# Retention, gated convolution and feed-forward layers over 1024 tokens

A Trainium2 kernel in Tile, and a series of changes to it. Each change is traced through the code, then its result is given.

The kernel runs a retention layer, a gated convolution layer and their feed-forward layers on 1024 tokens of width 1024, and ends with a normalised output. Each float32 operand of the large products is split into a high and a low part, and `mm3` makes three matmuls of the parts into a PSUM bank. Most large products use a seven-product block scheme: `down` walks `seq` over products 1, 5, 6, 3, 7, 4, 2, keeps running sums in the bank groups "A" and "B", and adds them, scaled by `gate`, into the tiles of `H`. Work of neighbouring stages is queued in `hooks` and popped between matmul groups. All tiles come from tagged pools, and the scheduler orders engines and DMAs with semaphores that it derives from the accesses to each tile.

## The inputs

The reference program's inputs, by name, type and shape:

~~~text
x: float32 [1, 1024, 1024]
c: float32 [1, 1024]
ctx: float32 [1, 256, 1024]
c_ctx: float32 [1024]
ada_w: float32 [2, 1024, 6144]
ada_b: float32 [2, 6144]
norm_mix: float32 [2, 1024]
norm_ffn: float32 [2, 1024]
ret_w_qkvg: float32 [1, 1024, 6144]
ret_w_o: float32 [1, 2048, 1024]
conv_w_in: float32 [1, 1024, 3072]
conv_w: float32 [1, 3, 1024]
conv_w_out: float32 [1, 1024, 1024]
ffn_w1: float32 [2, 1024, 2816]
ffn_w3: float32 [2, 1024, 2816]
ffn_w2: float32 [2, 2816, 1024]
final_norm: float32 [1024]
~~~

## The kernel

This version passes the check below. Parts that the changes do not touch are left out, as marked.

~~~python
from collections import deque
from contextlib import ExitStack
import numpy as np
import concourse.bass as bass
import concourse.tile as tile
from concourse import mybir
from concourse._compat import with_exitstack
from concourse.masks import make_identity
F32 = mybir.dt.float32
F32R = mybir.dt.float32r
I32 = mybir.dt.int32
AF = mybir.ActivationFunctionType
ALU = mybir.AluOpType
P = 128
D = 1024
T = 1024
CTX = 256
TB = 512
NTB = T // TB
KT = D // P
HEADS = 4
DK = 256
DV = 512
NCH = T // P
NCX = CTX // P
FH = 2816
FT = FH // P
EPS = 1e-6
OT = HEADS * DV // P
ADA = ((0, 2), (0, 4), (0, 3), (0, 5), (1, 1), (1, 0), (1, 2), (1, 4), (1, 3), (1, 5))
C_ADAB = 0
C_NMIX = 96
C_NFFN = 112
C_FIN = 128
C_CONV = 136
N_COLS = 160
N_UNITS = 38
N_EXTRA = 6
N_TILES = 12
W_AHEAD = 8
G_AHEAD = 3
ADA_EARLY = 42
@with_exitstack
def hybrid_kernel(ctx: ExitStack, tc: tile.TileContext, a: dict):
    nc = tc.nc
    const = ctx.enter_context(tc.tile_pool(name="const", bufs=1))
    up = ctx.enter_context(tc.tile_pool(name="up", bufs=N_UNITS))
    tp = ctx.enter_context(tc.tile_pool(name="tp", bufs=N_TILES))
    sm = ctx.enter_context(tc.tile_pool(name="sm", bufs=4))
    dr = ctx.enter_context(tc.tile_pool(name="dr", bufs=1, space=bass.MemoryType.DRAM))
    pp = ctx.enter_context(
        tc.tile_pool(name="pp", bufs=8, space=bass.MemoryType.PSUM, reuse_waits="tile")
    )
    def unit():
        return up.tile([P, 2, 512], F32R, tag="u", name="u")
    def raw():
        return up.tile([P, 1024], F32, tag="u", name="raw")
    def ttile():
        return tp.tile([P, 512], F32, tag="t", name="tt")
    first_phase = ExitStack()
    extra = {"e": first_phase.enter_context(tc.tile_pool(name="ep", bufs=N_EXTRA))}
    def raw2():
        return extra["e"].tile([P, 1024], F32, tag="e", name="raw2")
    def next_phase():
        first_phase.close()
        extra["l"] = ctx.enter_context(tc.tile_pool(name="lp", bufs=2 * N_EXTRA))
    def ttile2():
        return extra["l"].tile([P, 512], F32, tag="l", name="t2")
    def bank():
        return pp.tile([P, 512], F32, tag="p", name="ps")
    cols = const.tile([P, N_COLS], F32, name="cols")
    nc.sync.dma_start(cols, a["cols"])
    cc = const.tile([P, KT, 2], F32, name="cc")
    nc.sync.dma_start(cc, a["cc"])
    sc = const.tile([P, KT, 2], F32, name="sc")
    nc.scalar.activation(sc, cc, AF.Silu)
    ident = const.tile([P, P], F32, name="ident")
    make_identity(nc, ident)
    ones = const.tile([P, P], F32, name="ones")
    nc.vector.memset(ones, 1.0)
    hooks = deque()
    def nothing():
        pass
    def unit_done(n=1):
        for _ in range(n):
            if hooks:
                work = hooks.popleft()
                work()
                if work is nothing:
                    return
    def flush():
        while hooks:
            hooks.popleft()()
    def split(dst_hi, dst_lo, src, eng=None):
        nc.scalar.copy(dst_hi, src)
        (eng or nc.vector).tensor_sub(dst_lo, src, dst_hi.bitcast(F32))
    def mm3(ps, w_hi, w_lo, x_hi, x_lo, first, last, group=True):
        kw = {} if group else {"skip_group_check": True}
        nc.tensor.matmul(ps, w_hi, x_lo, start=first, stop=False, **kw)
        nc.tensor.matmul(ps, w_lo, x_hi, start=False, stop=False, **kw)
        nc.tensor.matmul(ps, w_hi, x_hi, start=False, stop=last, **kw)
    def rsqrt(dst, v, n):
        s = sm.tile([P, 8], I32, tag="rs_i", name="rs_i")
# ... lines 104 to 109 left out
        for _ in range(3):
            u = sm.tile([P, 8], F32, tag="rs_u", name="rs_u")
# ... lines 112 to 118 left out
    def to_scale(s, gain):
        nc.vector.scalar_tensor_tensor(s, s, 1.0, gain, op0=ALU.add, op1=ALU.mult)
    def ada_raw(b):
        out = []
        for half in range(2):
            r = raw()
            nc.sync.dma_start(r, a["ada_w"][b, :, half * 1024 : (half + 1) * 1024])
            out += [r[:, k * 256 : (k + 1) * 256] for k in range(4)]
        return out
    mods = {k: const.tile([P, KT], F32, name=f"ada_{k[0]}_{k[1]}") for k in ADA}
    gains = {(0, 4): C_NFFN, (1, 1): C_NMIX + 8, (1, 4): C_NFFN + 8}
    c_row = const.tile([P, D], F32, name="c_row")
# ... lines 131 to 140 left out
    def ada_start():
        nc.sync.dma_start(c_row, a["c_row"].to_broadcast([P, D]))
        nc.scalar.activation(c_row, c_row, AF.Silu)
        ada_load(0)
        ada_load(1)
    def ada_next():
# ... lines 147 to 153 left out
        if ct == 0:
            ada_sums[i, n] = sm.tile([P, 2, KT], F32, tag="ada", name="ada")
# ... lines 156 to 169 left out
    def until(ready):
        while not ready():
            hooks.popleft()()
    def urgent(work):
        hooks.extendleft(reversed(work))
    def ada_both(i, chunk, mid=nothing):
# ... lines 176 to 194 left out
        out = const.tile([P, KT, 2], F32, name=f"adab_{i}_{chunk}")
# ... lines 196 to 200 left out
        return out
    def sq_add(acc, h, first, n=512, eng=nc.vector):
        if first:
            nc.scalar.activation(acc[:, :n], h, AF.Square)
        else:
            s = ttile()
            nc.scalar.activation(s[:, :n], h, AF.Square)
            eng.tensor_tensor(acc[:, :n], acc[:, :n], s[:, :n], op=ALU.add)
    def rstd(acc, nb, ps):
        for j in range(nb):
            nc.tensor.matmul(
                ps[:, j : j + 1], acc[:, j * P : (j + 1) * P], ones[:, 0:1],
                start=True, stop=True,
            )
        v = sm.tile([P, 8], F32, tag="rs_v", name="rs_v")
        nc.vector.tensor_scalar(
            v[:, :nb], ps[:, :nb], 1.0 / D, EPS, op0=ALU.mult, op1=ALU.add
        )
        y = sm.tile([P, 8], F32, tag="rs_y", name="rs_y")
        rsqrt(y[:, :nb], v[:, :nb], nb)
        return y
    def rstd_diag(acc, n):
        nb = n // P
        y = rstd(acc, nb, bank())
# ... lines 225 to 230 left out
    def spread(dg, n):
        rb = bank()
        nc.tensor.matmul(rb[:, :n], ones, dg[:, :n], start=True, stop=True)
        return rb
    def modulated(dst_hi, dst_lo, h, s, sh, rb, n, eng=None):
        nc.vector.scalar_tensor_tensor(
            h, h, s, rb[:, :n], op0=ALU.mult, op1=ALU.mult
# ... lines 238 to 246 left out
    def load_raw(src, nk, alloc=raw):
        out = []
        for j in range(2):
            r = alloc()
            nc.sync.dma_start(r[:, : nk * P], src[:, j * nk * P : (j + 1) * nk * P])
            out.append(r)
        return out
# ... lines 254 to 277 left out
    def load_pair(src, nk):
        out = {}
        for step in pair_steps(out, src, nk):
            step()
        return out
    def grouped(steps, n):
        def run(i):
            for step in steps[i : i + n]:
                step()
        return [lambda i=i: run(i) for i in range(0, len(steps), n)]
    def product(xs, w, nk, tb, j):
        ps = bank()
        for kt in range(nk):
            x = xs[kt, tb]
            mm3(ps, *w[kt, j], x[:, 0], x[:, 1], kt == 0, kt == nk - 1)
        return ps
    def linear(xs, nk, blocks, order, pops):
        ws = {}
        def weights(n):
            if n < len(blocks) and n not in ws:
                src = blocks[n][0]
                ws[n] = src if isinstance(src, dict) else load_pair(src, nk)
# ... lines 300 to 308 left out
    def in_parts(src):
        u = unit()
        split(u[:, 0], u[:, 1], src)
        return u
    S_X = {1: (0, 0), 2: (1, 0), 3: (1, 1)}
    S_ALL = range(1, 8)
    S_AHEAD = 4
    def x_parts(xc, n, kt, t):
        u = unit()
        split(u[:, 0], u[:, 1], t)
        xc[n][kt] = u
    def x_sums(xc, b, kt):
        x11, x12, x21, x22 = (b[kt + 4 * i, j] for i in range(2) for j in range(2))
        def step(n, dst, p, q):
            nc.vector.tensor_sub(dst, p, q)
            x_parts(xc, n, kt, dst)
        def seven():
            nc.vector.tensor_sub(x21, x21, x12)
            step(7, x12, x12, x11)
# ... lines 328 to 332 left out
        }
    def winograd(xc, blocks, tail, alloc=raw, order=(0, 1), also=nothing):
        seq = [(0, 2), (0, 1)]
        for p in range(len(blocks)):
# ... lines 337 to 339 left out
        def load(p, j):
            if p < len(blocks):
                r = alloc()
                nc.sync.dma_start(r, blocks[p][0][:, j * 1024 : (j + 1) * 1024])
                raws[p] = [*raws.get(p, ()), r[:, :512], r[:, 512:]]
# ... lines 345 to 365 left out
        def loads():
            load(0, 0)
            load(0, 1)
        ahead = [loads] + [lambda i=i: weight(i) for i in range(S_AHEAD)]
        return ahead, lambda: winograd_products(xc, blocks, tail, seq, ws, weight, order, also)
    def winograd_products(xc, blocks, tail, seq, ws, weight, order, also):
        banks, m = {}, {}
        for i, (p, n) in enumerate(seq):
# ... lines 374 to 409 left out
    def spilled(name, *counts, shape=(P, 512)):
        if not counts:
            return dr.tile(list(shape), F32, name=name)
        return [spilled(f"{name}_{i}", *counts[1:], shape=shape) for i in range(counts[0])]
# ... lines 414 to 422 left out
    def piece(src):
        out = []
        for e in range(2):
            r = raw2()
            nc.sync.dma_start(r, src[:, e * 1024 : (e + 1) * 1024])
            out += [r[:, :512], r[:, 512:]]
        return out
# ... lines 430 to 442 left out
    def ctx_load(n):
        if n < 2 * len(ctx_blocks):
            c_raws[n] = piece(ctx_blocks[n // 2][n % 2])
    def ctx_weight(b, kt):
        if b < len(ctx_blocks):
            c_ws[b, kt] = in_parts(c_raws[2 * b + kt // 4][kt % 4])
# ... lines 449 to 472 left out
    def load_x(tb):
        for kt in range(KT):
            nc.sync.dma_start(xt[kt, tb], a["xT"][kt, tb])
    def x_hooks(tb):
        box = {}
        def sq(k2):
            if k2 == 0:
                box["acc"] = ttile()
            for kt in (2 * k2, 2 * k2 + 1):
                sq_add(box["acc"], xt[kt, tb], kt == 0, TB, nc.gpsimd)
        def diag():
            box["dg"] = rstd_diag(box["acc"], TB)
# ... lines 485 to 498 left out
    def x_operand(n, kt):
        if n in S_X:
            i, j = S_X[n]
            x_parts(xc, n, kt, xt[kt + 4 * i, j])
            return
        if kt not in x_made:
            x_made[kt] = x_sums(xc, xt, kt)
        x_made[kt][n]()
    def operand_hooks(n):
        return [lambda kt=kt: x_operand(n, kt) for kt in range(4)]
    kdec = const.tile([P, HEADS, NCH + NCX, 2], F32, name="kdec")
    nc.scalar.dma_start(kdec, a["kdec"])
    odec = const.tile([P, HEADS, 2], F32, name="odec")
# ... lines 512 to 518 left out
    ss = [sm.tile([P, NCH], F32, name=f"ss{h}", bufs=1) for h in range(HEADS)]
    ys = [sm.tile([P, NCH], F32, name=f"ys{h}", bufs=1) for h in range(HEADS)]
    def chunk(n, d):
        return NCH + n if n < NCX else (n - NCX if d == 0 else NCH + NCX - 1 - n)
    def get(key, src):
        if key not in loaded:
            t = ttile2() if key[0] in roomy else ttile()
            nc.sync.dma_start(t, src)
            loaded[key] = t
    def load_update(h, n, d):
        c = chunk(n, d)
        get(("k", h, c // 2, d), k_d[h][c // 2])
        get(("v", h, c), v_d[h][c])
    def load_read(h, n, d):
        c = chunk(n, d)
        for m in range(2):
            get(("q", h, c // 4, m), q_d[h][m][c // 4])
        if d == 0:
            get(("s", h, c // 4), s_d[h][c // 4])
            get(("v", h, c), v_d[h][c])
    def value(h, c):
        if (h, c) not in vs:
            v = loaded["v", h, c]
            t = unit()
            nc.scalar.copy(t[:, 0], v)
            nc.gpsimd.tensor_sub(t[:, 1], v, t[:, 0].bitcast(F32))
            vs[h, c] = t
    def prepare_update(h, n, d):
# ... lines 547 to 550 left out
        t = pool.tile([P, 2, DK], F32R, tag=tag, name="kh")
# ... lines 552 to 557 left out
    def prepare_read(h, n, d):
        if d == 0:
            value(h, chunk(n, d))
    def prepare_queries(h, n, d):
# ... lines 562 to 568 left out
        if d == 0 and (h, c // 4) not in sh:
            t = unit()
            split(t[:, 0], t[:, 1], loaded["s", h, c // 4])
            sh[h, c // 4] = t
    def update(h, n, d):
        c = chunk(n, d)
        if n == 0:
            st[d] = [bank(), bank()]
        v, k = vs[h, c], kh[h, n, d]
        for m in range(2):
            mm3(
                st[d][m], k[:, 0, m * P : (m + 1) * P], k[:, 1, m * P : (m + 1) * P],
                v[:, 0], v[:, 1], n == 0, True, n == 0,
            )
        if n >= NCX - 1:
            f = float(np.exp((n - NCX + 1) * P * lg[h][d]))
            s_hl[d] = []
            for m in range(2):
                s = unit()
                nc.scalar.activation(s[:, 0], st[d][m], AF.Copy, scale=f)
                nc.vector.scalar_tensor_tensor(
                    s[:, 1], st[d][m], f, s[:, 0].bitcast(F32),
                    op0=ALU.mult, op1=ALU.subtract,
                )
                s_hl[d].append(s)
# ... lines 594 to 616 left out
    def rms(h):
        vv = sm.tile([P, 8], F32, tag="rs_v", name="rs_v")
        nc.vector.tensor_scalar(vv, ss[h], 1.0 / DV, EPS, op0=ALU.mult, op1=ALU.add)
        rsqrt(ys[h], vv, NCH)
    def gate(h, c):
        if c < NCH:
            gt = ttile()
            nc.sync.dma_start(gt, g_d[h][c])
            gates[h, c] = gt
# ... lines 626 to 639 left out
    def o_finish():
        while o_late:
            o_late.pop()()
# ... lines 643 to 651 left out
        def part(*k):
            return o_parts[p, *k, c4 // 2]
        def store(dst, src):
            if c4 % 2:
                nc.gpsimd.dma_start(dst[:, c4 - 1 : c4 + 1].rearrange("p c x -> p (c x)"), src)
# ... lines 657 to 681 left out
    def ahead(i, on_read, on_update, d):
        if i < len(seq):
            if seq[i][0] is not None:
                on_read(*seq[i][0], d)
            for u in seq[i][1]:
                on_update(*u, d)
    roomy = ["v", "k"]
    def start():
        for i in range(3):
            for d in range(2):
                ahead(i, load_read, load_update, d)
        for d in range(2):
            ahead(0, prepare_read, prepare_update, d)
        roomy.remove("k")
    def no_update(h, n, d):
        pass
# ... lines 698 to 729 left out
    T_ORDER = (2, 1, 5, 6, 7, 4, 3)
    T_PIECE = {2: ("12",), 1: ("11",), 5: ("21", "22")}
    def by_tokens(blocks):
        seq = [(p, n) for p in range(len(blocks)) for n in T_ORDER]
        raws, ws = {}, {}
        def load_piece(p, name):
            raws[p, name] = piece(blocks[p][0][int(name[0]) - 1, int(name[1]) - 1])
        def load(i):
            if i < len(seq):
                p, n = seq[i]
                for name in T_PIECE.get(n, ()):
                    load_piece(p, name)
            if 2 <= i < len(seq) + 2 and seq[i - 2][1] == 6:
                load_piece(seq[i - 2][0], "12")
        def weight(i, kt):
            if i < len(seq):
                p, n = seq[i]
                wa, wb, wc, wd = (
                    raws[p, k][kt] if (p, k) in raws else None for k in ("11", "12", "21", "22")
                )
                src = {1: wa, 2: wb, 3: wb, 4: wd, 5: wc, 6: wc}.get(n)
                if n == 5:
                    nc.vector.tensor_add(wc, wc, wd)
                elif n == 6:
                    nc.vector.tensor_sub(wc, wc, wa)
                elif n == 7:
                    src = ttile()
                    nc.vector.tensor_sub(src, wd, wc)
                elif n == 3:
                    nc.vector.tensor_sub(wb, wb, wc)
                ws[i, kt] = in_parts(src)
        def loads():
            load(0)
            load(1)
        ahead = [loads] + [lambda kt=kt: weight(0, kt) for kt in range(4)]
        return ahead, lambda at={}: by_tokens_products(blocks, seq, ws, load, weight, at)
    def by_tokens_products(blocks, seq, ws, load, weight, at):
        banks, m = {}, {}
        for i, (p, n) in enumerate(seq):
            if i in at:
                at[i]()
            load(i + 2)
            until(lambda: len(xc[n]) == 4 and len(ws) >= 4)
            consume = blocks[p][1]
            w = [ws.pop((i, kt)) for kt in range(4)]
            for t in range(4):
                weight(i + 1, t)
                first = n in (1, 2, 5)
                where = {2: "b", 5: "c", 3: "c"}.get(n, "a"), t
                if first:
                    banks[where] = bank()
                ps = banks[where]
                for kt in range(4):
                    x = xc[n][kt][:, :, t * P : (t + 1) * P]
                    mm3(
                        ps, x[:, 0], x[:, 1], w[kt][:, 0], w[kt][:, 1],
                        first and kt == 0, kt == 3, False,
                    )
                if n in (2, 6, 7):
                    m[n, t] = ttile()
                    nc.scalar.copy(m[n, t], ps)
                if n in (1, 3):
                    r = m.pop((2 if n == 1 else 6, t))
                    nc.vector.tensor_add(r, r, ps)
                    consume(0, t if n == 1 else 4 + t, r, True)
                if n == 7:
                    r = m.pop((7, t))
                    nc.vector.tensor_add(r, r, banks["c", t])
                    consume(1, 4 + t, r, True)
                if n == 4:
                    consume(1, t, ps, False)
                unit_done()
                if t % 2:
                    blocks[p][2]()
    def turned(h, c0, k2):
        ps = bank()
        for e in range(2):
            for m in range(2):
                o = e * DK + m * P
                nc.tensor.transpose(ps[:, o : o + P], k2[m][:, e * P : (e + 1) * P], ident)
        t = ttile()
        nc.scalar.copy(t, ps)
        nc.scalar.dma_start(k_d[h][c0 // 2], t)
    def scores(h, tb, qs, ks):
        ps = bank()
        for c in range(4):
            o = c * P
            for m in range(2):
# ... lines 818 to 820 left out
                )
        t = ttile()
        nc.vector.tensor_tensor(
            t.rearrange("p (c i) -> p c i", c=4), ps.rearrange("p (c i) -> p c i", c=4),
            mask[:, h].unsqueeze(1).to_broadcast([P, 4, P]), op=ALU.mult,
        )
        nc.scalar.dma_start(s_d[h][tb], t)
    rope = {}
    def load_rope():
        rope["t"] = [raw(), raw()]
        for e in range(2):
            nc.scalar.dma_start(rope["t"][e], a["rope"][:, e])
        mask_t = ttile()
        nc.scalar.dma_start(mask_t, a["mask"])
        rope["mask"] = mask_t.rearrange("p (h i) -> p h i", h=HEADS)
    def rotary(alloc, done):
        early = {}
        def consume(j, tb, ps, own):
            if tb not in early:
                early[tb] = ps
                return
            cos, sin = (r[:, tb * TB : (tb + 1) * TB] for r in rope["t"])
            x = early.pop(tb)
            first, other = (sin, cos) if j == 0 else (cos, sin)
            r, c = alloc(), ttile()
            out = [r[:, :TB], r[:, TB:]]
            nc.gpsimd.tensor_tensor(out[0], x, first, op=ALU.mult)
            nc.gpsimd.tensor_tensor(x, x, other, op=ALU.mult)
            nc.vector.tensor_tensor(c, ps, sin if j else cos, op=ALU.mult)
            nc.vector.tensor_tensor(out[1], ps, cos if j else sin, op=ALU.mult)
            def sums():
                if j:
                    nc.vector.tensor_sub(out[0], out[0], c)
                else:
                    nc.vector.tensor_sub(out[0], c, out[0])
                nc.vector.tensor_add(out[1], out[1], x)
                done(tb, out)
            urgent([nothing, sums])
# ... lines 859 to 861 left out
        def queries(tb, out):
            qs[tb] = out
            for m in range(2):
                nc.scalar.dma_start(q_d[h][m][tb], out[m])
        def keys(tb, ks):
            def both():
                for e in range(2):
                    turned(h, tb * 4 + e * 2, [k[:, e * 2 * P : (e + 1) * 2 * P] for k in ks])
            hooks.extend([lambda: scores(h, tb, qs[tb], ks), both])
# ... lines 871 to 874 left out
    def valued(p):
        def consume(j, c, ps, own):
            t = ps
            if not own:
                t = ttile()
                nc.scalar.copy(t, ps)
            nc.scalar.dma_start(v_d[2 * p + j][c], t)
        return consume
    def gated(p):
        def consume(j, c, ps, own):
            t = ps if own else ttile()
            nc.scalar.activation(t, ps, AF.Silu)
            nc.scalar.dma_start(g_d[2 * p + j][c], t)
        return consume
# ... lines 889 to 892 left out
    hooks.extend(operand_hooks(1) + mod1)
    for n in T_ORDER[2:]:
        hooks.extend(operand_hooks(n))
    v_ahead, v_products = by_tokens(
        [(a["w_v"][p], valued(p), ada_next if p else nothing) for p in range(2)]
    )
    qk_ahead, qk_products = winograd(
        xc, [x for h in range(HEADS) for x in head_blocks(h)], (S_AHEAD + 1, lambda: urgent(g_ahead)), raw2
    )
    g_ahead, g_products = by_tokens([(a["w_g"][p], gated(p), ada_next) for p in range(2)])
    last = 2 * len(T_ORDER) - 1
    def close():
        next_phase()
        start()
    ctx_layer(v_ahead)
    hooks.append(ada_start)
    v_products({last - 1: load_rope, last: lambda: urgent(qk_ahead)})
    mask = rope["mask"]
    qk_products()
    rope.clear()
    g_products({last: close})
    H = {}
    D_OUT = {1: (0, 0), 5: (1, 1), 6: (0, 1), 3: (0, 1), 7: (1, 1), 2: (0, 0), 4: (1, 0)}
    D_AHEAD = 3
    TOKENS = slice(0, TB)
    LATER = slice(0, TB // 2), slice(TB // 2, TB)
    D_LOADS = 3
    def down(src, nh, w, gate, residual, order, consume, then=(), last=False):
        seq = [(n, i) for n in (1, 5, 6, 3, 7, 4, 2) for i in range(nh)]
        wr, ws, xl, xs, accs = {}, {}, {}, {}, {}
        def w_load(k, half):
            if k not in wr:
                wr[k] = raw()
            c = slice(half * 512, (half + 1) * 512)
            nc.sync.dma_start(wr[k][:, c], w[k][:, c])
        loaded = [0]
        def x_loads(end, must=False):
            while loaded[0] < min(end, len(seq)):
                m = loaded[0]
                if src(*seq[m]) is None:
                    if not must:
                        return
                    until(lambda: src(*seq[m]) is not None)
                xl[m] = ttile()
                dst, x = xl[m], src(*seq[m])
                if len(x.shape) == 3:
                    dst = dst.rearrange("p (c t) -> p c t", c=4)
                nc.sync.dma_start(dst, x)
                loaded[0] += 1
        def operands(m):
            x_loads(m + 1, True)
            x_loads(m + 1 + D_LOADS)
            if m >= len(seq):
                return
            n, i = seq[m]
            xs[m] = in_parts(xl.pop(m))
            wa, wc = wr[i][:, :512], wr[i][:, 512:]
            if n != 1:
                wb, wd = wr[nh + i][:, :512], wr[nh + i][:, 512:]
            if n == 5:
                nc.vector.tensor_add(wc, wc, wd)
            elif n == 6:
                nc.vector.tensor_sub(wc, wc, wa)
            if n in (3, 7):
                t = ttile()
                nc.vector.tensor_sub(t, wb if n == 3 else wd, wc)
            else:
                t = wa if n == 1 else {5: wc, 6: wc, 2: wb, 4: wd}[n]
            ws[m] = in_parts(t)
        def load_h(n):
            j, r = D_OUT[n]
            for kt in range(4 * j, 4 * j + 4):
                H[kt, order[r]] = ttile() if n == 1 else ttile2()
                nc.sync.dma_start(H[kt, order[r]], residual(kt, order[r]))
        def norm_steps(tb):
            box = {}
            def diag():
                box["dg"] = rstd_diag(accs[tb], TB)
            def bank_of(i, step):
                if i == 0:
                    box["rb"] = spread(box["dg"], TB)
                step(box["rb"])
            return [diag, nothing] + [lambda i=i, f=f: bank_of(i, f) for i, f in enumerate(consume(tb))]
        def complete(kt, tb, t):
            h = H[kt, tb]
            if tb not in accs:
                accs[tb] = ttile()
                nc.scalar.activation(accs[tb], h, AF.Square)
            else:
                sq_add(accs[tb][:, t], h[:, t], False, t.stop - t.start)
            if not last:
                nc.scalar.dma_start(h_d[kt][tb], h)
        ahead = [lambda i=i: w_load(i, 0) for i in range(nh)]
        ahead[3:3] = [lambda: x_loads(D_LOADS)]
        ahead += [lambda m=m: operands(m) for m in range(D_AHEAD)]
        def step(ps, c, w, x, t, first, end):
            k = slice(c * P, (c + 1) * P)
            mm3(ps[:, t], w[:, 0, k], w[:, 1, k], x[:, 0, t], x[:, 1, t], first, end, False)
        def run():
            banks, kept = {}, []
            def finished(n, c, ps, t):
                j, r = D_OUT[n]
                kt, tb = 4 * j + c, order[r]
                h, ps = H[kt, tb][:, t], ps[:, t]
                nc.vector.scalar_tensor_tensor(
                    h, ps, gate[:, kt : kt + 1], h, op0=ALU.mult, op1=ALU.add
                )
                if n in (3, 7, 2, 4):
                    complete(kt, tb, t)
                if last and n in (2, 4):
                    result_tile(kt, t)
            for m, (n, i) in enumerate(seq):
                which = "A" if n in (1, 6, 7, 4) else "B"
                if i == 0:
                    if n in (1, 5, 6, 7):
                        load_h({1: 1, 5: 5, 6: 6, 7: 4}[n])
                    if n == 5:
                        until(lambda: src(2, nh - 1) is not None)
                    if n in (1, 5, 2):
                        banks[which] = [bank() for _ in range(4)]
                    if n == 4:
                        hooks.extend(then[:1])
                        hooks.extend(norm_steps(order[1]))
                        hooks.extend(then[1:])
                    if n == 2 and last:
                        hooks.extend(
                            lambda kt=kt: result_turn(kt, LATER[0]) for kt in range(4, KT)
                        )
                if n == 1:
                    w_load(i, 1)
                    w_load(nh + i, 1)
                if n == 6:
                    w_load(nh + i, 0)
                until(lambda: m in ws)
                operands(m + D_AHEAD)
                w, x = ws.pop(m), xs.pop(m)
                t = TOKENS
                if last and n == 2:
                    kept.append((w, x))
                    t = LATER[0]
                for c in range(4):
                    step(banks[which][c], c, w, x, t, n in (1, 5, 2) and i == 0, i == nh - 1)
                if i == nh - 1:
                    for c in range(4):
                        finished(n, c, banks[which][c], t)
                unit_done(2 if n in (1, 2, 4) or nh == 4 else 1)
            if last:
                flush()
                acc = accs[order[0]]
                for c in range(4):
                    ps = bank()
                    for i, (w, x) in enumerate(kept):
                        step(ps, c, w, x, LATER[1], i == 0, i == nh - 1)
                    finished(2, c, ps, LATER[1])
                    if c == 0:
                        for kt in range(4):
                            result_turn(kt, LATER[0])
                        y = result_norm(acc, LATER[0])
                    if c == 1:
                        result_end(y, LATER[0])
                        for kt in range(4, KT):
                            result_turn(kt, LATER[1])
                    if c > 1:
                        result_turn(c - 2, LATER[1])
                y = result_norm(acc, LATER[1])
                for c in (2, 3):
                    result_turn(c, LATER[1])
                result_end(y, LATER[1])
            else:
                hooks.extend(norm_steps(order[0]))
        return ahead, run
    def h_of(kt, tb):
        return h_d[kt][tb]
    def x_steps(n_pairs):
        parts, have = {}, set()
        def put(n, pr, t):
            (nc.scalar if n < 4 else nc.gpsimd).dma_start(x_d[n - 1][pr], t)
            have.add((n, pr))
        def take(pr, i, j, t):
            parts[pr, i, j] = t
            if (i, j) != (0, 1):
                put({(0, 0): 1, (1, 0): 2, (1, 1): 3}[i, j], pr, t)
            if all((pr, i, j) in parts for i in range(2) for j in range(2)):
                x11, x12, x21, x22 = (parts.pop((pr, i, j)) for i in range(2) for j in range(2))
                t2, t4 = [], []
                def one():
                    nc.vector.tensor_sub(x12, x12, x11)
                    put(5, pr, x12)
                    t2.append(ttile2())
                    nc.vector.tensor_sub(t2[0], x22, x12)
                    put(6, pr, t2[0])
                def two():
                    nc.vector.tensor_sub(x11, t2[0], x11)
                    put(7, pr, x11)
                    t4.append(ttile2())
                    nc.vector.tensor_sub(t4[0], x21, t2[0])
                    put(4, pr, t4[0])
                hooks.extend([nothing] * (4 if pr == 0 else 0) + [one, two])
        return take, lambda n, pr: x_d[n - 1][pr] if (n, pr) in have else None
    def modulator(xs, s, sh):
        def one(kt, tb, rb):
            x = unit()
            modulated(
                x[:, 0], x[:, 1], H[kt, tb], s[:, kt : kt + 1], sh[:, kt : kt + 1], rb, TB,
                nc.vector,
            )
            xs[kt, tb] = x
        return lambda tb: [lambda rb, kt=kt: one(kt, tb, rb) for kt in range(KT)]
    def up_layer(xs, w_plain, blocks, n_plain, tail, order, also=nothing):
        tiles = {(kt, r): H[kt, tb] for kt in range(KT) for r, tb in enumerate(order)}
        xc = {n: {} for n in S_ALL}
        sums = [x_sums(xc, tiles, kt) for kt in range(4)]
        ahead, products = winograd(
            xc, blocks[n_plain:], (7, lambda: hooks.extend(tail)), raw, order, also
        )
        hooks.extend(ahead[:3])
# ... lines 1109 to 1111 left out
        plain = [(w_plain, blocks[0][1])] + blocks[1:n_plain]
        linear(xs, KT, plain, order, 4)
        for n, (i, j) in S_X.items():
            xc[n].update({kt: xs[kt + 4 * i, order[j]] for kt in range(4)})
        products()
        flush()
    def ffn(i, xs, w_plain, consume, order, then=(), last=False):
        sv = {}
        take, src = x_steps(FT // 2)
        def pair(pr):
            def act(j, tb, ps, own):
                t = ps if own else ttile()
                nc.scalar.activation(t, ps, AF.Silu)
                sv[pr, j, tb] = t
            def mul(j, tb, ps, own):
                t = sv.pop((pr, j, tb))
                nc.vector.tensor_tensor(t, t, ps, op=ALU.mult)
                take(pr, j, order.index(tb), t)
            return [(a["w1"][i, pr], act), (a["w3"][i, pr], mul)]
        count = iter(range(10**6))
        def also():
            n = next(count)
            if i == 0 and n == 12:
                ada_load(ADA_EARLY)
                ada_load(ADA_EARLY + 1)
            elif n > 12 and n % 3 == 0:
                ada_next()
        ahead, run = down(
            src, FT // 2, a["w2"][i], mods[i, 5], h_of, order, consume, then, last
        )
        blocks = [x for pr in range(FT // 2) for x in pair(pr)]
        up_layer(xs, w_plain, blocks, 2, grouped(ahead, 3), order, also)
        run()
    def result(tb):
        def one(kt, rb):
            t = ttile()
            nc.vector.scalar_tensor_tensor(
                t, H[kt, tb], cols[:, C_FIN + kt : C_FIN + kt + 1], rb,
                op0=ALU.mult, op1=ALU.mult,
            )
            nc.sync.dma_start(a["outT"][kt * P : (kt + 1) * P], t)
        return [lambda rb, kt=kt: one(kt, rb) for kt in range(KT)]
    r_banks = {}
    half = KT // 2
    def result_turn(kt, t):
        for tt in range(t.start // P, t.stop // P):
            k = tt, kt // half
            if k not in r_banks:
                r_banks[k] = bank()
            o = kt % half * P
            nc.tensor.transpose(
                r_banks[k][:, o : o + P], H[kt, 1][:, tt * P : (tt + 1) * P], ident
            )
    def result_tile(kt, t):
        h = H[kt, 1][:, t]
        nc.scalar.activation(h, h, AF.Copy, scale=cols[:, C_FIN + kt : C_FIN + kt + 1])
    def result_norm(acc, t):
        return rstd(acc[:, t], (t.stop - t.start) // P, bank())
    def result_end(y, t):
        t0 = t.start // P
        for e in (1, 0):
            for tt in range(t0, t.stop // P):
                r = ttile()
                ps, f = r_banks.pop((tt, e)), y[:, tt - t0 : tt - t0 + 1]
                if tt % 2:
                    nc.scalar.activation(r, ps, AF.Copy, scale=f)
                else:
                    nc.vector.tensor_scalar(r, ps, f, None, op0=ALU.mult)
                nc.sync.dma_start(a["out"][tt * P : (tt + 1) * P, e * 512 : (e + 1) * 512], r)
    o_ready = set()
    def o_src(n, i):
        p, b = i // 4, i % 4
        k, tb = S_X.get(n, (0 if n == 5 else 1, 0))
        if 2 * p + k not in o_ready:
            return None
        src = og_d[2 * p + k][tb] if n in S_X else os_d[{5: 0, 6: 1, 7: 2, 4: 3}[n]][p]
        return src[:, :, b * P : (b + 1) * P]
    fx, w_plain = {}, {}
    o_ahead, o_run = down(
        o_src, OT // 2, a["w_o"], mods[0, 2], lambda kt, tb: a["xT"][kt, tb], (0, 1),
        modulator(fx, mods[0, 4], mods[0, 3]),
        grouped(pair_steps(w_plain, a["w1"][0, 0], KT), 2),
    )
    for i, (r, _) in enumerate(seq):
        for d in range(2):
            ahead(i, read, update, d)
            ahead(i + 1, prepare_read, prepare_update, d)
            ahead(i + 2, prepare_queries, no_update, d)
            ahead(i + 3, load_read, load_update, d)
            unit_done(2 if i > 2 * NCH else 1)
            if i == len(seq) - W_AHEAD and d == 0:
                hooks.extend(grouped(o_ahead, 4))
        if r is not None and r[1] == steps - 1:
            h = r[0]
            rms(h)
            for c in range(G_AHEAD):
                gate(h, c)
            hooks.append(nothing)
            hooks.extend(lambda h=h, c=c: finish(h, c) for c in range(NCH))
            hooks.extend([o_finish, lambda h=h: o_ready.add(h)])
    o_run()
    xs, w_conv = {}, {}
# ... lines 1214 to 1217 left out
    def conv_tap(k, ft):
        o = C_CONV + k * 8 + ft
        return cols[:, o : o + 1]
    cx = {}
    def conv_blocks(pr):
        def gates_c(j, tb, ps, own):
            t = ps
            if not own:
                t = ttile()
                nc.scalar.copy(t, ps)
            cx[pr, j, tb] = t
        def gated_x(j, tb, ps, own):
            t = cx[pr, j, tb]
            nc.vector.tensor_tensor(t, t, ps, op=ALU.mult)
        held = []
        def conv(j, tb, ps, own):
            if (j, tb) == (0, 0):
                held.append(ps)
                return
            if held:
                conv_one(0, 0, held.pop())
            conv_one(j, tb, ps)
        def conv_one(j, tb, ps):
            ft = pr + 4 * j
            y = ttile()
            x, other = cx[pr, j, tb], cx[pr, j, 1 - tb]
            nc.scalar.activation(y, x, AF.Copy, scale=conv_tap(1, ft))
            pieces = [(0, y[:, 1:], x[:, : TB - 1]), (2, y[:, : TB - 1], x[:, 1:])]
            if tb == 0:
                pieces.append((2, y[:, TB - 1 :], other[:, :1]))
            else:
                pieces.append((0, y[:, :1], other[:, TB - 1 :]))
            for k, dst, src in pieces:
                nc.vector.scalar_tensor_tensor(
                    dst, src, conv_tap(k, ft), dst, op0=ALU.mult, op1=ALU.add
                )
            nc.vector.tensor_tensor(y, y, ps, op=ALU.mult)
            take(pr, j, tb, y)
        return [
# ... lines 1257 to 1270 left out
def _constants():
# ... lines 1272 to 1274 left out
    ang = np.concatenate(
        [pos.astype(np.float32)[None] * freqs[:, None] for pos in (tok // 64, tok % 64)]
    ).astype(np.float64)
    rope = np.stack([np.cos(ang), np.sin(ang)], axis=1)
    h = np.arange(HEADS)
    lf = np.log1p(-np.exp2(-5.0 - h)).astype(np.float32).astype(np.float64)
    lb = np.log1p(-np.exp2(-5.5 - h)).astype(np.float32).astype(np.float64)
    scale = DK**-0.5
    p = np.arange(P)
    kdec = np.zeros((P, HEADS, NCH + NCX, 2), np.float64)
    for c in range(NCH):
        i = (c * P + p)[:, None]
        kdec[:, :, c, 0] = np.exp(-(i + 1) * lf) * scale
        kdec[:, :, c, 1] = np.exp((i - T) * lb) * scale
    for c in range(NCX):
        i = (c * P + p)[:, None]
        kdec[:, :, NCH + c, 0] = np.exp((CTX - 1 - i) * lf) * scale
        kdec[:, :, NCH + c, 1] = np.exp(i * lb) * scale
    odec = np.stack([np.exp((p[:, None] + 1) * lf), np.exp((P - p[:, None]) * lb)], axis=2)
    j, i = p[:, None, None], p[None, None, :]
    both = np.where(j < i, 1.0, np.where(j == i, 2.0, np.exp((j - i) * (lf + lb)[None, :, None])))
    mask = both * np.exp(-(j + 1) * lf[None, :, None]) * scale
    return {
        "rope": rope.astype(np.float32),
# ... lines 1299 to 1302 left out
def _blocks(w, nk):
    return w.reshape(nk, P, -1, 2, P).transpose(2, 1, 3, 0, 4).reshape(-1, P, nk * 256)
def _col(v):
    return v.reshape(-1, KT, P).transpose(2, 0, 1).reshape(P, -1)
def _layout(i):
# ... lines 1308 to 1311 left out
    def pieces(x):
        x = x.reshape(2, 4, P, -1, 2, 512).transpose(3, 4, 0, 2, 1, 5)
        return x.reshape(-1, 2, 2, P, 2048)
    def rows(w):
        return w.reshape(-1, P, w.shape[-1])
    def paired(w):
        x = w.reshape(D, 2, -1, P).transpose(0, 2, 1, 3).reshape(D, -1)
        return _blocks(x, KT)
    heads = i["ret_w_o"][0].reshape(HEADS, DV, D)
    arrays = {
        "xT": i["x"][0].reshape(NTB, TB, KT, P).transpose(2, 0, 3, 1),
        "cxT": i["ctx"][0].reshape(CTX, KT // 2, 2, P).transpose(1, 3, 2, 0)
        .reshape(KT // 2, P, 2 * CTX),
        "cc": np.stack([_col(i["c"][0]), _col(i["c_ctx"])], axis=2),
        "cols": np.concatenate(
            [_col(i["ada_b"]), _col(i["norm_mix"]), _col(i["norm_ffn"]), _col(i["final_norm"]),
             _col(i["conv_w"][0])], axis=1,
# ... lines 1329 to 1345 left out
    }
    arrays.update(_constants())
    return {k: np.ascontiguousarray(v) for k, v in arrays.items()}
def kernel(**inputs):
# ... lines 1350 to 1354 left out
    for name, v in given.items():
        arrays[f"in_{name}"] = v
        aps[name] = nc.dram_tensor(
            f"in_{name}", v.shape, mybir.dt.from_np(v.dtype), kind="ExternalInput"
        ).ap()
    aps["outT"] = nc.dram_tensor("out_T", (D, TB), F32, kind="ExternalOutput").ap()
    aps["out"] = nc.dram_tensor("out", (T - TB, D), F32, kind="ExternalOutput").ap()
# ... lines 1362 to 1367 left out
~~~

## The check

Each version is built for the chip and then run in the instruction-level simulator with its race detector on. The run must end, and the outputs must be finite and agree with the reference within bounds. A version can fail by a data race (a PSUM bank conflict among them), a semaphore race, a deadlock, NaN or inf, wrong values, a read of memory that it has not written, or a refusal by the build. The simulator fills memory that was never written with NaN and refuses most reads of bytes that still belong to an earlier tile. Tile gives a tile its slot at its first write; tiles of one tag take their slots in the order in which the code first writes them, while other ready work may be reordered; a deadlock over slots is found when the kernel is built.

## Change 1, to the kernel above

~~~diff
--- before.py
+++ after.py
@@ -917,6 +917,7 @@
     TOKENS = slice(0, TB)
     LATER = slice(0, TB // 2), slice(TB // 2, TB)
     D_LOADS = 3
+    D_FIRST = (1, 5, 6)
     def down(src, nh, w, gate, residual, order, consume, then=(), last=False):
         seq = [(n, i) for n in (1, 5, 6, 3, 7, 4, 2) for i in range(nh)]
         wr, ws, xl, xs, accs = {}, {}, {}, {}, {}
@@ -925,6 +926,8 @@
                 wr[k] = raw()
             c = slice(half * 512, (half + 1) * 512)
             nc.sync.dma_start(wr[k][:, c], w[k][:, c])
+        def w_add(i):
+            nc.gpsimd.dma_start(wr[i][:, 512:], w[nh + i][:, 512:], accum_op=ALU.add)
         loaded = [0]
         def x_loads(end, must=False):
             while loaded[0] < min(end, len(seq)):
@@ -949,9 +952,7 @@
             wa, wc = wr[i][:, :512], wr[i][:, 512:]
             if n != 1:
                 wb, wd = wr[nh + i][:, :512], wr[nh + i][:, 512:]
-            if n == 5:
-                nc.vector.tensor_add(wc, wc, wd)
-            elif n == 6:
+            if n == 6:
                 nc.vector.tensor_sub(wc, wc, wa)
             if n in (3, 7):
                 t = ttile()
@@ -959,11 +960,19 @@
             else:
                 t = wa if n == 1 else {5: wc, 6: wc, 2: wb, 4: wd}[n]
             ws[m] = in_parts(t)
-        def load_h(n):
-            j, r = D_OUT[n]
-            for kt in range(4 * j, 4 * j + 4):
-                H[kt, order[r]] = ttile() if n == 1 else ttile2()
-                nc.sync.dma_start(H[kt, order[r]], residual(kt, order[r]))
+        def load_h():
+            for kt in range(4, KT):
+                H[kt, order[0]] = ttile2()
+                nc.sync.dma_start(H[kt, order[0]], residual(kt, order[0]))
+        def update(n, kt, tb, ps, t):
+            g = gate[:, kt : kt + 1]
+            if n in D_FIRST:
+                h = H[kt, tb] = ttile() if n == 1 else ttile2()
+                nc.scalar.activation(h, ps, AF.Copy, scale=g)
+                nc.gpsimd.dma_start(h, residual(kt, tb), accum_op=ALU.add)
+            else:
+                h, ps = H[kt, tb][:, t], ps[:, t]
+                nc.vector.scalar_tensor_tensor(h, ps, g, h, op0=ALU.mult, op1=ALU.add)
         def norm_steps(tb):
             box = {}
             def diag():
@@ -993,10 +1002,7 @@
             def finished(n, c, ps, t):
                 j, r = D_OUT[n]
                 kt, tb = 4 * j + c, order[r]
-                h, ps = H[kt, tb][:, t], ps[:, t]
-                nc.vector.scalar_tensor_tensor(
-                    h, ps, gate[:, kt : kt + 1], h, op0=ALU.mult, op1=ALU.add
-                )
+                update(n, kt, tb, ps, t)
                 if n in (3, 7, 2, 4):
                     complete(kt, tb, t)
                 if last and n in (2, 4):
@@ -1004,8 +1010,8 @@
             for m, (n, i) in enumerate(seq):
                 which = "A" if n in (1, 6, 7, 4) else "B"
                 if i == 0:
-                    if n in (1, 5, 6, 7):
-                        load_h({1: 1, 5: 5, 6: 6, 7: 4}[n])
+                    if n == 7:
+                        load_h()
                     if n == 5:
                         until(lambda: src(2, nh - 1) is not None)
                     if n in (1, 5, 2):
@@ -1021,6 +1027,7 @@
                 if n == 1:
                     w_load(i, 1)
                     w_load(nh + i, 1)
+                    w_add(i)
                 if n == 6:
                     w_load(nh + i, 0)
                 until(lambda: m in ws)
~~~

The change makes `w_add` form the `wc + wd` sum by an accumulating DMA, and makes `update` write the scaled product into `H` and add the residual by another, leaving `load_h` for one quarter. Two things are to be checked: whether each accumulating DMA is ordered between the earlier write of its bytes and their next read, and whether the later first writes of `H` leave `ttile` and `ttile2` slots obtainable.

Step `i` of product 1 issues `w_load(i, 1)`, which fills `wr[i][:, 512:]`, then `w_add(i)`, which adds `w[nh + i][:, 512:]` into the same bytes from the GpSimd queue. The Trainium skill's page "DMA: Bandwidth & Descriptors" gives accumulation to that queue and asks for a semaphore wait around other accesses of the bytes; for these DMAs the scheduler derives the waits from the tile dependencies. The first reader is `operands` for `(5, i)`, index `nh + i`, called at step `nh + i - 3`: step 8 for `i = 0` and `nh = 11`. Load, addition and split are therefore chained, and `n == 6` starts from `wc + wd`. In `update`, `activation` writes `h`, the DMA adds the residual, and products 2, 7 and 3 touch `h` only afterwards.

By `D_OUT`, product 1 takes four `ttile` tiles, products 5 and 6 take four `ttile2` tiles each, and `load_h` four more: 12 `ttile2` tiles for `2 * N_EXTRA` slots. Each `H` tile keeps its last use while no first write comes earlier than the old `load_h`, so no line holds more tiles than the passing kernel holds there.

Verdict: it passes the check.

Result: the version passed the check.

## Change 2, to the kernel above

This one passes the check and is taken as given; some later changes start from it.

~~~diff
--- before.py
+++ after.py
@@ -1151,7 +1151,7 @@
             )
             nc.sync.dma_start(a["outT"][kt * P : (kt + 1) * P], t)
         return [lambda rb, kt=kt: one(kt, rb) for kt in range(KT)]
-    r_banks = {}
+    r_tiles, r_banks = {}, {}
     half = KT // 2
     def result_turn(kt, t):
         for tt in range(t.start // P, t.stop // P):
~~~

## Change 3, on top of change 2

~~~diff
--- before.py
+++ after.py
@@ -973,34 +973,31 @@
                     box["rb"] = spread(box["dg"], TB)
                 step(box["rb"])
             return [diag, nothing] + [lambda i=i, f=f: bank_of(i, f) for i, f in enumerate(consume(tb))]
-        def complete(kt, tb, t):
+        def complete(kt, tb):
             h = H[kt, tb]
-            if tb not in accs:
+            new = tb not in accs
+            if new:
                 accs[tb] = ttile()
-                nc.scalar.activation(accs[tb], h, AF.Square)
-            else:
-                sq_add(accs[tb][:, t], h[:, t], False, t.stop - t.start)
+            sq_add(accs[tb], h, new)
             if not last:
                 nc.scalar.dma_start(h_d[kt][tb], h)
         ahead = [lambda i=i: w_load(i, 0) for i in range(nh)]
         ahead[3:3] = [lambda: x_loads(D_LOADS)]
         ahead += [lambda m=m: operands(m) for m in range(D_AHEAD)]
-        def step(ps, c, w, x, t, first, end):
+        def step(ps, c, w, x, first, end):
             k = slice(c * P, (c + 1) * P)
-            mm3(ps[:, t], w[:, 0, k], w[:, 1, k], x[:, 0, t], x[:, 1, t], first, end, False)
+            mm3(ps, w[:, 0, k], w[:, 1, k], x[:, 0], x[:, 1], first, end, False)
         def run():
             banks, kept = {}, []
-            def finished(n, c, ps, t):
+            def finished(n, c, ps):
                 j, r = D_OUT[n]
                 kt, tb = 4 * j + c, order[r]
-                h, ps = H[kt, tb][:, t], ps[:, t]
+                h = H[kt, tb]
                 nc.vector.scalar_tensor_tensor(
                     h, ps, gate[:, kt : kt + 1], h, op0=ALU.mult, op1=ALU.add
                 )
                 if n in (3, 7, 2, 4):
-                    complete(kt, tb, t)
-                if last and n in (2, 4):
-                    result_tile(kt, t)
+                    complete(kt, tb)
             for m, (n, i) in enumerate(seq):
                 which = "A" if n in (1, 6, 7, 4) else "B"
                 if i == 0:
@@ -1016,7 +1013,8 @@
                         hooks.extend(then[1:])
                     if n == 2 and last:
                         hooks.extend(
-                            lambda kt=kt: result_turn(kt, LATER[0]) for kt in range(4, KT)
+                            f for kt in range(4, KT)
+                            for f in (lambda kt=kt: result_tile(kt), lambda kt=kt: result_turn(kt))
                         )
                 if n == 1:
                     w_load(i, 1)
@@ -1026,38 +1024,27 @@
                 until(lambda: m in ws)
                 operands(m + D_AHEAD)
                 w, x = ws.pop(m), xs.pop(m)
-                t = TOKENS
-                if last and n == 2:
+                held = last and n == 2
+                if held:
                     kept.append((w, x))
-                    t = LATER[0]
-                for c in range(4):
-                    step(banks[which][c], c, w, x, t, n in (1, 5, 2) and i == 0, i == nh - 1)
+                for c in range(3 if held else 4):
+                    step(banks[which][c], c, w, x, n in (1, 5, 2) and i == 0, i == nh - 1)
                 if i == nh - 1:
-                    for c in range(4):
-                        finished(n, c, banks[which][c], t)
+                    for c in range(3 if held else 4):
+                        finished(n, c, banks[which][c])
                 unit_done(2 if n in (1, 2, 4) or nh == 4 else 1)
             if last:
                 flush()
-                acc = accs[order[0]]
-                for c in range(4):
-                    ps = bank()
-                    for i, (w, x) in enumerate(kept):
-                        step(ps, c, w, x, LATER[1], i == 0, i == nh - 1)
-                    finished(2, c, ps, LATER[1])
-                    if c == 0:
-                        for kt in range(4):
-                            result_turn(kt, LATER[0])
-                        y = result_norm(acc, LATER[0])
-                    if c == 1:
-                        result_end(y, LATER[0])
-                        for kt in range(4, KT):
-                            result_turn(kt, LATER[1])
-                    if c > 1:
-                        result_turn(c - 2, LATER[1])
-                y = result_norm(acc, LATER[1])
-                for c in (2, 3):
-                    result_turn(c, LATER[1])
-                result_end(y, LATER[1])
+                for kt in range(3):
+                    result_tile(kt)
+                for i, (w, x) in enumerate(kept):
+                    step(banks["B"][3], 3, w, x, i == 0, i == nh - 1)
+                    if i >= nh - 6 and i % 2:
+                        result_turn((i - nh + 6) // 2, range(3))
+                finished(2, 3, banks["B"][3])
+                result_tile(3)
+                result_turn(3, range(3))
+                result_end(accs[order[0]])
             else:
                 hooks.extend(norm_steps(order[0]))
         return ahead, run
@@ -1153,30 +1140,33 @@
         return [lambda rb, kt=kt: one(kt, rb) for kt in range(KT)]
     r_tiles, r_banks = {}, {}
     half = KT // 2
-    def result_turn(kt, t):
-        for tt in range(t.start // P, t.stop // P):
+    def result_turn(kt, tts=range(4)):
+        for tt in tts:
             k = tt, kt // half
             if k not in r_banks:
                 r_banks[k] = bank()
             o = kt % half * P
             nc.tensor.transpose(
-                r_banks[k][:, o : o + P], H[kt, 1][:, tt * P : (tt + 1) * P], ident
+                r_banks[k][:, o : o + P], r_tiles[kt][:, tt * P : (tt + 1) * P], ident
             )
-    def result_tile(kt, t):
-        h = H[kt, 1][:, t]
-        nc.scalar.activation(h, h, AF.Copy, scale=cols[:, C_FIN + kt : C_FIN + kt + 1])
-    def result_norm(acc, t):
-        return rstd(acc[:, t], (t.stop - t.start) // P, bank())
-    def result_end(y, t):
-        t0 = t.start // P
+    def result_tile(kt):
+        r_tiles[kt] = ttile()
+        nc.scalar.activation(
+            r_tiles[kt], H[kt, 1], AF.Copy, scale=cols[:, C_FIN + kt : C_FIN + kt + 1]
+        )
+    def result_end(acc):
+        ps = r_banks[3, 0] = bank()
+        y = rstd(acc, 4, ps)
+        for kt in range(4):
+            result_turn(kt, (3,))
         for e in (1, 0):
-            for tt in range(t0, t.stop // P):
+            for tt in range(4):
                 r = ttile()
-                ps, f = r_banks.pop((tt, e)), y[:, tt - t0 : tt - t0 + 1]
+                ps = r_banks[tt, e]
                 if tt % 2:
-                    nc.scalar.activation(r, ps, AF.Copy, scale=f)
+                    nc.scalar.activation(r, ps, AF.Copy, scale=y[:, tt : tt + 1])
                 else:
-                    nc.vector.tensor_scalar(r, ps, f, None, op0=ALU.mult)
+                    nc.vector.tensor_scalar(r, ps, y[:, tt : tt + 1], None, op0=ALU.mult)
                 nc.sync.dma_start(a["out"][tt * P : (tt + 1) * P, e * 512 : (e + 1) * 512], r)
     o_ready = set()
     def o_src(n, i):
~~~

The change replaces the final half-token passes by holding back one column block of product 2, and scales results into `r_tiles` before transposing. Two things are to be checked: whether the eight `pp` banks suffice for `banks["B"]`, `r_banks` and the norm's banks in order of first write, and whether every `result_turn` reads a written `r_tiles` tile and fills each `r_banks` quarter after `rstd` has used `r_banks[3, 0]`.

Pool `pp` has eight slots. Group "A" is last read by `finished` of product 4. Product 2 then first writes `banks["B"][0]` to `[2]`: three. The steps of `norm_steps(order[1])` stand earlier in `hooks`, so their banks have had their last reader when the queued `result_turn` calls first write `r_banks[0..3, 1]`: seven. In the tail `banks["B"][3]` makes eight, but `finished` has already read the first three, which leaves five. At `i = 5`, with `nh = 11`, `r_banks[0..2, 0]` come in: eight again. `finished(2, 3, banks["B"][3])` frees one, and `r_banks[3, 0]` is first written only after it. The eight banks suffice. In tag "t", each of `r_tiles[4..7]` is last read by the turn queued directly after it, so one at a time joins `H[0..3, 1]`, `accs[order[0]]` and at most four loads in `xl`: ten of 12. The tail, with `xl` empty, adds `r_tiles[0..3]` to the first five: nine, and a square's `s` makes ten.

For `kt` from 4 to 7, `hooks` holds `result_tile(kt)` directly before `result_turn(kt)`. Tiles 0 to 2 are written after `flush()` and turned at `i = 5, 7, 9`; tile 3 is written before its own turn. In `result_end`, `rstd` reads its four columns of `r_banks[3, 0]`; the four transposes come later in the code on the same tile, so they wait for that read and overwrite all 512 columns. Every bank has four written quarters when it is scaled.

Verdict: it passes the check.

Result: the version passed the check.

## Change 4, on top of change 2

~~~diff
--- before.py
+++ after.py
@@ -1160,11 +1160,15 @@
                 r_banks[k] = bank()
             o = kt % half * P
             nc.tensor.transpose(
-                r_banks[k][:, o : o + P], H[kt, 1][:, tt * P : (tt + 1) * P], ident
+                r_banks[k][:, o : o + P], r_tiles[kt][:, tt * P : (tt + 1) * P], ident
             )
     def result_tile(kt, t):
-        h = H[kt, 1][:, t]
-        nc.scalar.activation(h, h, AF.Copy, scale=cols[:, C_FIN + kt : C_FIN + kt + 1])
+        if kt not in r_tiles:
+            r_tiles[kt] = ttile()
+        nc.scalar.activation(
+            r_tiles[kt][:, t], H[kt, 1][:, t], AF.Copy,
+            scale=cols[:, C_FIN + kt : C_FIN + kt + 1],
+        )
     def result_norm(acc, t):
         return rstd(acc[:, t], (t.stop - t.start) // P, bank())
     def result_end(y, t):
~~~

The change makes `result_tile` write its scaled values into separate `r_tiles` from `ttile` instead of over `H`, and makes `result_turn` transpose those. Two things are to be checked: whether the `N_TILES` slots of tag `"t"` cover `r_tiles`, `H`, `accs` and the temporaries live together around product 2, and whether each half of an `r_tiles` tile is written before `result_turn` reads it.

Tag "t" has 12 slots. In the last `down`, `load_h(1)` took four for `H[0..3, 1]`. `finished` of product 4 takes one for `accs[order[0]]` and four for `r_tiles[4..7]`. `finished(2, c, ...)` on `LATER[0]` takes `r_tiles[0..2]` for `c` from 0 to 2. That is 4 + 1 + 4 + 3 = 12, and at `c = 3` `sq_add` needs a thirteenth for `s = ttile()`.

None can be freed first. Each `H[kt, 1]` is still to be squared on `LATER[1]` into another `s`, which comes later in the tag's order. `accs[order[0]]` waits for those sums. `r_tiles[4..7]` are last read by `result_turn(kt, LATER[1])`, which first writes `r_banks[2, 1]`. In tag "p" that bank follows the one of `result_norm(acc, LATER[0])`, whose matmul reads the accumulator that lacks the stalled square. `r_tiles[0..2]` are last read later still.

As for the halves, `result_tile` stands before every `result_turn` of its half, with `TOKENS` covering both halves for `kt` from 4 to 7. That order holds, but the square of tile 3 never gets its slot.

Verdict: it deadlocks.

Result: the version deadlocked.

~~~text
DeadlockException: Deadlock detected!
Tile tt_21888 (needed by I-21889, InstActivation from kernel.py::207) is waiting for a slot of tag 't' of pool 'tp' (bufs=12); all of that tag's slots are held by tt_20075, tt_20077, tt_20079, tt_20081, tt_21643, tt_21645, tt_21651, tt_21657, tt_21663, tt_21873, tt_21879, tt_21885.
If the tiles on a line above must be live at the same time, raise bufs= for their tag or give some of them another tag.
  line 1366, in kernel: with tile.TileContext(nc) as tc:
~~~

## Change 5, on top of change 1

~~~diff
--- before.py
+++ after.py
@@ -1158,7 +1158,7 @@
             )
             nc.sync.dma_start(a["outT"][kt * P : (kt + 1) * P], t)
         return [lambda rb, kt=kt: one(kt, rb) for kt in range(KT)]
-    r_banks = {}
+    r_tiles, r_banks = {}, {}
     half = KT // 2
     def result_turn(kt, t):
         for tt in range(t.start // P, t.stop // P):
@@ -1167,11 +1167,15 @@
                 r_banks[k] = bank()
             o = kt % half * P
             nc.tensor.transpose(
-                r_banks[k][:, o : o + P], H[kt, 1][:, tt * P : (tt + 1) * P], ident
+                r_banks[k][:, o : o + P], r_tiles[kt][:, tt * P : (tt + 1) * P], ident
             )
     def result_tile(kt, t):
-        h = H[kt, 1][:, t]
-        nc.scalar.activation(h, h, AF.Copy, scale=cols[:, C_FIN + kt : C_FIN + kt + 1])
+        if kt not in r_tiles:
+            r_tiles[kt] = ttile()
+        nc.scalar.activation(
+            r_tiles[kt][:, t], H[kt, 1][:, t], AF.Copy,
+            scale=cols[:, C_FIN + kt : C_FIN + kt + 1],
+        )
     def result_norm(acc, t):
         return rstd(acc[:, t], (t.stop - t.start) // P, bank())
     def result_end(y, t):
~~~

The change has `result_tile` put scaled values into new `r_tiles` taken from `ttile`, leaving `H` unscaled, and has `result_turn` read them. Two things are to be checked: whether each `LATER` half of `r_tiles[kt]` is written before its transposes, and whether the `"t"` tiles alive at once, with the `H` tiles that `update` takes from `ttile` for `n == 1`, fit in `N_TILES` slots.

For `kt` from 4 to 7, `finished` of product 4 calls `result_tile` with `TOKENS`, so both halves are written before product 2 queues the turns on `LATER[0]`. For `kt` from 0 to 3, the first half is written in the last step of product 2 and the second in the tail, each before the `result_turn` that reads it. The halves are in order.

Tag "t" has 12 slots. `update` for `n == 1` takes four for `H[0..3, 1]`, which live to the tail. Product 4 adds `accs[order[0]]` and `r_tiles[4..7]`: nine. On `LATER[0]`, product 2 adds `r_tiles[0..2]`: twelve. At `c = 3`, `sq_add` asks for `s`, a thirteenth.

Each `H[kt, 1]` must still be squared on `LATER[1]` into a later `s`, so it stays, and the accumulator waits for those sums. `r_tiles[4..7]` wait for turns into `r_banks[2, 1]`, a bank first written after that of `result_norm(acc, LATER[0])`, whose matmul needs the square that cannot be made. `r_tiles[0..2]` are last read after that. No slot can come free, and the build is stuck.

Verdict: it deadlocks.

Result: the version deadlocked.

~~~text
DeadlockException: Deadlock detected!
Tile tt_21888 (needed by I-21889, InstActivation from kernel.py::207) is waiting for a slot of tag 't' of pool 'tp' (bufs=12); all of that tag's slots are held by tt_20343, tt_20346, tt_20349, tt_20352, tt_21643, tt_21645, tt_21651, tt_21657, tt_21663, tt_21873, tt_21879, tt_21885.
If the tiles on a line above must be live at the same time, raise bufs= for their tag or give some of them another tag.
  line 1373, in kernel: with tile.TileContext(nc) as tc:
~~~
